# A change to a kernel

A Trainium2 kernel in raw Bass. Each change is traced through the code before it is run; then its result is given, and at the end why.

## The inputs

From the reference program:

~~~python
D_MODEL = 1024
BATCH = 1
SEQ = 1024
DEPTH = 2
NSA_HEADS = 8
NSA_KV_HEADS = 2
NSA_GROUP = NSA_HEADS // NSA_KV_HEADS
NSA_HEAD_DIM = 64
NSA_BRANCHES = 3
CMP_BLOCK = 32
CMP_STRIDE = 16
CMP_HIDDEN = 128
SEL_BLOCK = 64
SEL_TOPN = 8
WINDOW = 512
NSA_Q_BLOCK = 64
FORCE_BONUS = 1000.0
GLA_HEADS = 4
GLA_DK = 64
GLA_DV = 128
GLA_GATE_RANK = 16
GLA_TAU = 16.0
GLA_CHUNK = 64
MLA_HEADS = 16
MLA_NOPE = 64
MLA_ROPE = 32
MLA_V = 64
MLA_Q_LORA = 384
MLA_KV_LORA = 256
ROPE_THETA = 10000.0
ATTN_Q_BLOCK = 128
NORM_EPS = 1e-5
NEG_INF = -1e30
DEEPNORM_ALPHA = (2 * DEPTH) ** 0.25
DEEPNORM_BETA = (8 * DEPTH) ** -0.25
N_EVEN = (DEPTH + 1) // 2
N_ODD = DEPTH // 2
NSA_Q_W = NSA_HEADS * NSA_HEAD_DIM
NSA_KV_W = NSA_BRANCHES * 2 * NSA_KV_HEADS * NSA_HEAD_DIM
NSA_GATE_W = NSA_BRANCHES * NSA_HEADS
GLA_QK_W = GLA_HEADS * GLA_DK
GLA_V_W = GLA_HEADS * GLA_DV
EVEN_SPLITS = (NSA_Q_W, NSA_KV_W, NSA_GATE_W, NSA_Q_W, GLA_QK_W, GLA_QK_W, GLA_V_W, GLA_GATE_RANK, GLA_V_W)
def setup_inputs(seed: int = 0) -> dict:
    key = jax.random.key(seed)
    ks = jax.random.split(key, 19)
    def nrm(k, shape, scale):
        return jax.random.normal(k, shape, jnp.float32) * scale
    E, O = N_EVEN, N_ODD
    return {
        "x": nrm(ks[0], (BATCH, SEQ, D_MODEL), 1.0),
        "e_w_in": nrm(ks[1], (E, D_MODEL, EVEN_IN_W), D_MODEL ** -0.5),
        "e_cmp_pe": nrm(ks[2], (E, 2, CMP_BLOCK, NSA_HEAD_DIM), 0.02),
        "e_cmp_w1": nrm(ks[3], (E, 2, CMP_BLOCK * NSA_HEAD_DIM, CMP_HIDDEN), (CMP_BLOCK * NSA_HEAD_DIM) ** -0.5),
        "e_cmp_w2": nrm(ks[4], (E, 2, CMP_HIDDEN, NSA_HEAD_DIM), CMP_HIDDEN ** -0.5),
        "e_gla_w_gate": nrm(ks[5], (E, GLA_GATE_RANK, GLA_QK_W), GLA_GATE_RANK ** -0.5),
        "e_gla_b_gate": nrm(ks[6], (E, GLA_QK_W), 0.1),
        "e_gla_norm": 1.0 + nrm(ks[7], (E, GLA_DV), 0.02),
        "e_w_out": nrm(ks[8], (E, EVEN_OUT_W, D_MODEL), EVEN_OUT_W ** -0.5 * DEEPNORM_BETA),
        "e_ln_g": 1.0 + nrm(ks[9], (E, D_MODEL), 0.02),
        "e_ln_b": nrm(ks[10], (E, D_MODEL), 0.02),
        "o_w_in": nrm(ks[11], (O, D_MODEL, ODD_IN_W), D_MODEL ** -0.5),
        "o_q_norm": 1.0 + nrm(ks[12], (O, MLA_Q_LORA), 0.02),
        "o_w_uq": nrm(ks[13], (O, MLA_Q_LORA, MLA_HEADS * (MLA_NOPE + MLA_ROPE)), MLA_Q_LORA ** -0.5),
        "o_kv_norm": 1.0 + nrm(ks[14], (O, MLA_KV_LORA), 0.02),
        "o_w_ukv": nrm(ks[15], (O, MLA_KV_LORA, MLA_HEADS * (MLA_NOPE + MLA_V)), MLA_KV_LORA ** -0.5),
        "o_w_out": nrm(ks[16], (O, MLA_Z_W, D_MODEL), MLA_Z_W ** -0.5 * DEEPNORM_BETA),
        "o_ln_g": 1.0 + nrm(ks[17], (O, D_MODEL), 0.02),
        "o_ln_b": nrm(ks[18], (O, D_MODEL), 0.02),
    }
def setup_inputs(seed=0):
    import zlib
    import numpy as np
    out = dict(_drawn_inputs(seed))
    spreads = {}
    factors = {'e_cmp_pe': 8.0,
     'e_gla_w_gate': 3.61,
     'e_gla_b_gate': 8.0,
     'e_gla_norm': 8.0,
     'e_ln_g': 2.85,
     'e_ln_b': 2.861,
     'o_q_norm': 8.0,
     'o_kv_norm': 8.0,
     'o_ln_g': 2.877,
     'o_ln_b': 2.903}
    for name, (base, spread) in spreads.items():
        noise = np.random.default_rng([zlib.crc32(name.encode()), seed]).standard_normal(out[name].shape)
        drawn = base * np.exp(spread * noise) if base else spread * noise
        out[name] = __import__('jax').numpy.asarray(drawn.astype(out[name].dtype))
    for name, factor in factors.items():
        out[name] = (out[name] * factor).astype(out[name].dtype)
    return out
~~~

## The kernel

This version passes the check below. Parts that the changes do not touch are left out, as marked.

~~~python
from contextlib import ExitStack
import numpy as np
import concourse.bass as bass
from concourse import mybir
F32 = mybir.dt.float32
F32R = mybir.dt.float32r
BF16 = mybir.dt.bfloat16
ALU = mybir.AluOpType
ACT = mybir.ActivationFunctionType
AX = mybir.AxisListType
P = 128
SEQ = 1024
DM = 1024
TT = SEQ // P
KT = DM // P
CW = 512
# ... lines 17 to 35 left out
def positive_wait(eng, sem, value):
    if isinstance(value, int) and value <= 0:
        return
    eng.wait_ge(sem, value)
# ... lines 40 to 59 left out
    def sb(self, name, shape, dt=F32):
        return self.ctx.enter_context(self.nc.sbuf_tensor(f"{self.tag}_{name}", shape, dt))
# ... lines 62 to 67 left out
def project(core, tag, w_dram, runs, xh, xl, x_raw_dram=None):
    nc = core.nc
    sp = Space(nc, tag)
# ... lines 71 to 91 left out
        before = None
# ... lines 93 to 120 left out
    with nc.Block(f"{tag}_blk") as block:
# ... lines 122 to 138 left out
                for t in range(TT):
                    sync.wait_ge(silu_ready, 8 * silu_at[c] + t + 1)
                    sync.dma_start(run["silu"](t), so[:, t % 4, :]).then_inc(spilled[t % 4], 16)
            each_chunk(sync, load, spill)
            if silu_at:
                for s in range(4):
                    sync.wait_ge(spilled[s], 16 * (TT // 4) * len(silu_at))
        @block.scalar
        def _(act):
            def hi(run, c, i, ks):
                w = run["width"]
                for k in ks:
                    if with_x(c):
                        act.wait_ge(x_in[k % 2], 16 * (k // 2 + 1))
                        nc.scalar.activation(xh[:, k, :], xraw[:, k % 2, :], ACT.Copy).then_inc(xh_ready, 1)
                    act.wait_ge(raw_in[k % RAW], 16 * (c * (KT // RAW) + k // RAW + 1))
                    wait_split_slot(act, c, k)
                    nc.scalar.activation(wh[:, k % WR, 0:w], raw[:, k % RAW, 0:w], ACT.Copy).then_inc(hi_ready, 1)
            def silus(run, c):
                for t in range(TT):
                    act.wait_ge(acc_ready, 8 * c + t + 1)
                    positive_wait(act, spilled[t % 4], 16 * (2 * silu_at[c] + t // 4))
                    nc.scalar.activation(so[:, t % 4, :], ps[:, t, :], ACT.Silu).then_inc(silu_ready, 1)
            each_chunk(act, hi, silus)
        @block.gpsimd
        def _(pool):
            def lo(run, c, i, ks):
                w = run["width"]
                for k in ks:
                    pool.wait_ge(hi_ready, 8 * c + k + 1)
                    nc.gpsimd.tensor_tensor(wl[:, k % WR, 0:w], raw[:, k % RAW, 0:w],
                                            wh[:, k % WR, 0:w].bitcast(F32), ALU.subtract).then_inc(lo_ready, 1)
            each_chunk(pool, lo)
        @block.tensor
        def _(pe):
            def chunk(run, c, i, ks):
                w = run["width"]
                for k in ks:
                    slot = k % WR
                    pe.wait_ge(lo_ready, 8 * c + k + 1)
                    if with_x(c):
                        pe.wait_ge(xl_ready, k + 1)
                    for t in range(TT):
                        if k == 0:
                            wait_bank(pe, c, t)
                        if run["kind"] == "ch":
                            ct, th = t // 2, t % 2
                            ws = (wh[:, slot, ct * P:(ct + 1) * P], wl[:, slot, ct * P:(ct + 1) * P])
                            xs = (xh[:, k, th * CW:(th + 1) * CW], xl[:, k, th * CW:(th + 1) * CW])
                            last = mm3(pe, ps[:, t, :], ws, xs, k == 0, k == KT - 1)
                        else:
                            xs = (xh[:, k, t * P:(t + 1) * P], xl[:, k, t * P:(t + 1) * P])
                            ws = (wh[:, slot, 0:w], wl[:, slot, 0:w])
                            last = mm3(pe, ps[:, t, 0:w], xs, ws, k == 0, k == KT - 1)
                        if k == KT - 1:
                            last.then_inc(acc_ready, 1)
                    if k < KT - 1:
                        last.then_inc(slice_used, 1)
            each_chunk(pe, chunk)
        @block.vector
        def _(dve):
            def x_lo(run, c, i, ks):
                if with_x(c):
                    for k in ks:
                        dve.wait_ge(xh_ready, k + 1)
                        nc.vector.tensor_tensor(xl[:, k, :], xraw[:, k % 2, :], xh[:, k, :].bitcast(F32),
                                                ALU.subtract).then_inc(xl_ready, 1)
                if "silu" not in run and KT - 1 in ks:
                    for t in range(TT):
                        dve.wait_ge(acc_ready, 8 * c + t + 1)
                        dst, src = run["move"](ps, i, t)
                        nc.vector.tensor_copy(dst, src).then_inc(bank_free, 1)
            each_chunk(dve, x_lo)
    sp.close()
def gla(core, ch, mix, gv, og_dram, gate_dram):
    nc, d = core.nc, core.d
    sp = Space(nc, "gla")
    wg = sp.sb("w_gate", [17, 2 * P])
    ident = sp.sb("ident", [P, P])
    trisuf = sp.sb("tri_suffix", [P, 2 * P])
# ... lines 219 to 227 stand in the diff
    qd = sp.sb("q_d", [P, 2, 2, P])
    kd = sp.sb("k_d", [P, 2, GLA_H, P])
    kk = sp.sb("k_k", [P, 2, 2, P])
    kks = sp.sb("k_k_tok", [P, 2, 2 * P])
    cmask = sp.sb("causal", [P, GLA_H, GC], mybir.dt.int32)
    atm = sp.sb("a_t_masked", [P, 2, GLA_H, GC])
    st = sp.sb("state", [P, 3, 2, 2 * P])
    sq = sp.sb("square", [P, P])
    ss = sp.sb("sum_sq", [P, 2, GLA_H])
    var = sp.sb("var", [P, 2, GLA_H])
    rstd = sp.sb("rstd", [P, 2, GLA_H])
    gz = sp.sb("silu_gz", [P, 2, CW])
    on = sp.sb("o_norm", [P, 2, CW])
    og = sp.sb("o_gated", [P, 2, CW])
    p_ga = sp.ps("ga_pre", [P, CW])
    p_b = sp.ps("cums", [P, 2, 2 * P])
    p_kk = sp.ps("kk_tok", [P, CW])
    p_a = sp.ps("a_t", [P, 2 * GLA_H, GC])[:, 0:GLA_H, :]
    p_o = [sp.ps(f"o{i}", [P, GLA_H, P]) for i in range(2)]
    p_u = [sp.ps(f"upd{i}", [P, 2, 2 * P]) for i in range(2)]
    S = lambda n: core.sem(f"gla_{n}")
    consts_in, gz_in = S("consts_in"), [S("gz_in0"), S("gz_in1")]
# ... lines 250 to 255 stand in the diff
    o_ready, upd_ready, state_ready = S("o_ready"), S("upd_ready"), S("state_ready")
    ss_ready, var_ready, rstd_ready = S("ss_ready"), S("var_ready"), S("rstd_ready")
    on_ready, og_ready = S("on_ready"), S("og_ready")
    og_out = [S("og_out0"), S("og_out1")]
    sq_done = S("sq_done")
    with nc.Block("gla_blk") as block:
        @block.sync
        def _(sync):
            sync.dma_start(wg[:, :], d["gla_wg"]).then_inc(consts_in, 16)
            sync.dma_start(ident[:, :], d["ident"]).then_inc(consts_in, 16)
            sync.dma_start(trisuf[:, :], d["tri_suffix"]).then_inc(consts_in, 16)
            sync.dma_start(gn[:, :], d["gla_norm"]).then_inc(consts_in, 16)
            sync.dma_start(cmask[:, :, :], d["gla_causal"]).then_inc(consts_in, 16)
            for i in range(2):
                sync.dma_start(gz[:, i, :], gate_dram[i, :, CW:2 * CW]).then_inc(gz_in[i], 16)
            for i in range(TT):
                sync.wait_ge(og_ready, i + 1)
                sync.dma_start(og_dram[i, :, :], og[:, i % 2, :]).then_inc(og_out[i % 2], 16)
                if i + 2 < TT:
                    sync.dma_start(gz[:, i % 2, :], gate_dram[i + 2, :, CW:2 * CW]).then_inc(gz_in[i % 2], 16)
            for s in range(2):
                sync.wait_ge(og_out[s], 16 * (TT // 2))
        @block.gpsimd
        def _(pool):
            nc.gpsimd.memset(ga_t[:, :], 1.0).then_inc(ones_ready, 1)
            nc.gpsimd.memset(neg_half[:, :], -0.5).then_inc(half_ready, 1)
            nc.gpsimd.memset(st[:, :, :, :], 0.0).then_inc(st_zero, 1)
            nc.gpsimd.memset(kd[:, :, :, :], 0.0).then_inc(st_zero, 1)
            nc.gpsimd.memset(atm[:, :, :, :], 0.0).then_inc(st_zero, 1)
            def power(i):
                if i == 0:
                    pool.wait_ge(half_ready, 1)
                pool.wait_ge(var_ready, i + 1)
                positive_wait(pool, on_ready, 4 * (i - 1))
                nc.gpsimd.tensor_tensor(rstd[:, i % 2, :], var[:, i % 2, :], neg_half[:, :],
                                        ALU.pow).then_inc(rstd_ready, 1)
            for i in range(TT):
                power(i)
        @block.tensor
        def _(pe):
            pe.wait_ge(consts_in, 80)
            for t in range(TT):
                positive_wait(pe, ga_ready, t - 1)
                pe.transpose((p_ga, p_kk)[t % 2][0:16, 0:P], mix[:, t, C_GA:C_GA + 16],
                             ident[:, :]).then_inc(ga_tr, 1)
# ... lines 301 to 313 stand in the diff
                positive_wait(pe, kks_ready, i)
                for p in range(2):
                    last = pe.transpose(p_kk[:, p * P:(p + 1) * P], kk[:, i % 2, p, :], ident[:, :])
                last.then_inc(kk_tr, 1)
            def scores(i):
                positive_wait(pe, atm_ready, i)
                for hf in range(2):
                    for h in range(GLA_H):
                        c = slice(GC * hf, GC * hf + GC)
                        last = pe.matmul(p_a[c, h, :], kd[:, i % 2, h, c], qd[:, i % 2, h // 2, c],
                                         start=True, stop=True, skip_group_check=True)
                last.then_inc(a_ready, 1)
            def products(i):
                o = p_o[i % 2]
                pe.wait_ge(kks_ready, i + 1)
                for hf in range(2):
                    n = 2 * i + hf
                    c = slice(GC * hf, GC * hf + GC)
                    positive_wait(pe, state_ready, 4 * (n - 1))
                    for p in range(2):
                        last = pe.matmul(p_u[n % 2][:, p, :], kks[c, i % 2, p * P:(p + 1) * P],
                                         gv[c, i, p * 2 * P:(p + 1) * 2 * P], start=True, stop=True)
                    last.then_inc(upd_ready, 1)
                pe.wait_ge(atm_ready, i + 1)
                positive_wait(pe, on_ready, 4 * (i - 1))
                for hf in range(2):
                    n = 2 * i + hf
                    c = slice(GC * hf, GC * hf + GC)
                    for h in range(GLA_H):
                        pe.matmul(o[c, h, :], atm[c, i % 2, h, :], gv[c, i, h * P:(h + 1) * P],
                                  start=h == 0, stop=False, skip_group_check=True)
                    positive_wait(pe, state_ready, 4 * n)
                    for p in range(2):
# ... lines 347 to 357 stand in the diff
                    sums(i + 1)
# ... lines 359 to 372 stand in the diff
                positive_wait(act, state_ready, 8 * (i - 1))
                b = p_b[:, :, 0:P]
                nc.scalar.activation(eb[:, i % 2], b, ACT.Exp).then_inc(exps_ready, 1)
                nc.scalar.activation(enb[:, i % 2], b, ACT.Exp, scale=-1.0).then_inc(exps_ready, 1)
                nc.scalar.activation(es[:, i % 2], p_b[:, :, P:2 * P], ACT.Exp).then_inc(exps_ready, 1)
            def copies(i):
                act.wait_ge(kk_tr, i + 1)
                positive_wait(act, upd_ready, 2 * (i - 1))
                nc.scalar.activation(kks[:, i % 2, :], p_kk[:, 0:2 * P], ACT.Copy).then_inc(kks_ready, 1)
            def squares(i):
                act.wait_ge(o_ready, i + 1)
                positive_wait(act, var_ready, i - 1)
                for h in range(GLA_H):
                    positive_wait(act, sq_done, GLA_H * i + h)
# ... lines 387 to 397 stand in the diff
                squares(i)
        @block.vector
        def _(dve):
            dve.wait_ge(ones_ready, 1)
            for t in range(TT):
# ... lines 403 to 414 stand in the diff
                positive_wait(dve, kk_tr, i - 1)
                tok = slice(i * P, (i + 1) * P)
                nc.vector.tensor_tensor(kk[:, i % 2], ch[:, T_GK:T_GK + 2, tok], es[:, i % 2],
                                        ALU.mult).then_inc(dec_ready, 1)
                for q in range(2):
                    r = slice(64 * q, 64 * q + 64)
                    nc.vector.tensor_tensor(kd[r, i % 2, q:GLA_H:2, :], ch[r, T_GK:T_GK + 2, tok], enb[r, i % 2],
                                            ALU.mult).then_inc(dec_ready, 1)
                nc.vector.scalar_tensor_tensor(out=qd[:, i % 2], in0=ch[:, T_GQ:T_GQ + 2, tok], scalar=64 ** -0.5,
                                               in1=eb[:, i % 2], op0=ALU.mult, op1=ALU.mult).then_inc(dec_ready, 1)
            def causal(i):
                dve.wait_ge(a_ready, i + 1)
                positive_wait(dve, o_ready, i - 1)
                nc.vector.copy_predicated(atm[:, i % 2], cmask[:, :, :], p_a[:, :, :]).then_inc(atm_ready, 1)
            def state(i):
                for hf in range(2):
                    n = 2 * i + hf
                    dve.wait_ge(upd_ready, n + 1)
                    positive_wait(dve, o_ready, i)
                    positive_wait(dve, state_ready, 4 * n)
                    for p in range(2):
                        for q in range(2):
                            r = slice(64 * q, 64 * q + 64)
                            dec = eb[r, i % 2, p, GC * hf + GC - 1:GC * hf + GC]
                            nc.vector.scalar_tensor_tensor(
                                out=st[r, (n + 1) % 3, p, q * P:(q + 1) * P],
                                in0=st[r, n % 3, p, q * P:(q + 1) * P], scalar=dec,
                                in1=p_u[n % 2][r, p, q * P:(q + 1) * P], op0=ALU.mult, op1=ALU.add).then_inc(state_ready, 1)
            def norm(i):
                dve.wait_ge(sq_done, GLA_H * (i + 1))
                positive_wait(dve, rstd_ready, i - 1)
                nc.vector.tensor_scalar(var[:, i % 2, :], ss[:, i % 2, :], 1.0 / P, EPS, ALU.mult, ALU.add).then_inc(var_ready, 1)
                dve.wait_ge(rstd_ready, i + 1)
                positive_wait(dve, og_ready, i - 1)
                for h in range(GLA_H):
                    nc.vector.scalar_tensor_tensor(out=on[:, i % 2, h * P:(h + 1) * P], in0=p_o[i % 2][:, h, :],
                                                   scalar=rstd[:, i % 2, h:h + 1], in1=gn[:, :],
                                                   op0=ALU.mult, op1=ALU.mult).then_inc(on_ready, 1)
                dve.wait_ge(on_ready, 4 * (i + 1))
                dve.wait_ge(gz_in[i % 2], 16 * (i // 2 + 1))
                positive_wait(dve, og_out[i % 2], 16 * (i // 2))
                nc.vector.tensor_tensor(og[:, i % 2, :], on[:, i % 2, :], gz[:, i % 2, :], ALU.mult).then_inc(og_ready, 1)
            dve.wait_ge(st_zero, 3)
            dve.wait_ge(consts_in, 80)
            log_gate(0)
            decayed(0)
            for i in range(TT):
                if i + 1 < TT:
                    log_gate(i + 1)
                causal(i)
                state(i)
                if i + 1 < TT:
                    decayed(i + 1)
                norm(i)
    sp.close()
def over(ap, n):
    return ap.unsqueeze(2).broadcast_to([ap.shape[0], ap.shape[1], n])
def compressed(core, ch, mix, gates, onsa, seln):
    nc, d = core.nc, core.d
    sp = Space(nc, "cmp")
    ident = sp.sb("ident", [P, P])
    w1 = sp.sb("w1", [P, 2, CMP_BLOCK // 2, P])
    kz = sp.sb("kv_two_tokens", [P, 2, 3, SEQ])
    w2 = sp.sb("w2", [P, 2, DH])
    bias = sp.sb("alibi_window", [P, 8, 120])
    ovl = sp.sb("overlap", [P, 2 * NSEL])
    valid = sp.sb("valid", [P, 4, 2, NSEL])
    force = sp.sb("force", [P, 4, 2, NSEL])
    hin = sp.sb("h_in", [P, 4, NCMP])
    hex_ = sp.sb("h_exp", [P, 4, NCMP])
    hs = sp.sb("h_silu", [P, 4, NCMP])
    kc = sp.sb("k_cmp", [P, P])
    vc = sp.sb("v_cmp", [P, P])
    s = sp.sb("scores", [P, 2, 8, NCMP])
    pr = sp.sb("probs", [P, 2, 8, NCMP])
    prn = sp.sb("probs_n", [P, 2, 8, NCMP])
    mx = sp.sb("row_max", [P, 2, 8])
    mf = sp.sb("row_max_floor", [P, 2, 8])
    sm = sp.sb("row_sum", [P, 2, 8])
    sf = sp.sb("row_sum_floor", [P, 2, 8])
# ... lines 495 to 504 left out
    S = lambda n: core.sem(f"cmp_{n}")
# ... lines 506 to 516 left out
    with nc.Block("cmp_blk") as block:
        @block.sync
        def _(sync):
# ... lines 520 to 522 left out
            for dst, name in ((ident, "ident"), (w2, "cmp_w2"), (bias, "cmp_bias"),
# ... lines 524 to 592 left out
        def _(act):
# ... lines 594 to 597 left out
            nc.scalar.activation(gates[:, :, :], mix[:, :, C_GATE:C_GATE + 24], ACT.Exp, scale=-1.0).then_inc(gexp_ready, 1)
            act.wait_ge(hin_ready, 2)
            nc.scalar.activation(hex_[:, :, 0:N_CMP], hin[:, :, 0:N_CMP], ACT.Exp, scale=-1.0).then_inc(hexp_ready, 1)
# ... lines 601 to 605 left out
            for i in range(TT):
                act.wait_ge(sub_ready, i + 1)
                positive_wait(act, pn_ready, i - 1)
                nc.scalar.activation(pr[:, i % 2], s[:, i % 2], ACT.Exp).then_inc(p_ready, 1)
# ... lines 610 to 613 left out
        def _(dve):
# ... lines 615 to 619 left out
            nc.vector.tensor_scalar(gates[:, :, :], gates[:, :, :], 1.0, None, ALU.add).then_inc(gate_step, 1)
            dve.wait_ge(gate_step, 1)
            nc.vector.reciprocal(gates[:, :, :], gates[:, :, :]).then_inc(gate_step, 1)
# ... lines 623 to 642 left out
            def soft(i):
# ... lines 644 to 646 left out
                nc.vector.tensor_tensor(s[:, b], p_h[b][:, :].rearrange("p (a b) -> p a b", a=8),
                                        bias[:, :, 56 - 8 * i:56 - 8 * i + NCMP], ALU.add).then_inc(sb_ready, 1)
# ... lines 649 to 653 left out
                nc.vector.tensor_tensor(s[:, b], s[:, b], over(mf[:, b], NCMP), ALU.subtract).then_inc(sub_ready, 1)
# ... lines 655 to 665 left out
            def result(i):
# ... lines 667 to 669 left out
                nc.vector.tensor_tensor(onsa[:, i, :].rearrange("p (a b) -> p a b", a=8),
                                        p_h[3][:, :].rearrange("p (a b) -> p a b", a=8),
                                        over(gates[:, i, 0:8], DH), ALU.mult).then_inc(o_used, 1)
# ... lines 673 to 744 left out
class Softmax:
    def __init__(self, core, sp, tag, sched):
        self.core, self.nc, self.sched = core, core.nc, sched
# ... lines 748 to 757 left out
        S = lambda n: core.sem(f"{tag}_{n}")
# ... lines 759 to 791 left out
    def exp(self, act, it, s):
# ... lines 793 to 798 left out
        self.nc.scalar.activation(self.p[:, s % 4, 0:w], self.p_s[s % 2][:, 0:w], ACT.Exp,
                                  bias=self.nmx[:, s % 8:s % 8 + 1],
# ... lines 801 to 813 left out
    def lo(self, dve, it, m):
        sc, (s, b0, nb) = self.sched, self.sched.chunks[m]
        dve.wait_ge(self.hi_done, sc.m * it + m + 1)
        self.nc.vector.tensor_tensor(self.ptl[:, m % 4, 0:nb * P], self.p_t[m % 2][:, 0:nb * P],
                                     self.pth[:, m % 4, 0:nb * P].bitcast(F32), ALU.subtract).then_inc(self.lo_done, 1)
# ... lines 819 to 827 left out
def nsa_attention(core, ch, mix, gates, onsa, seln):
    nc, d = core.nc, core.d
    sp = Space(nc, "nsa2")
# ... lines 831 to 846 left out
    for br in range(2):
        for n in range(TT):
            for g, i in ((0, TT - 1 - n), (1, n)):
                lo = 0 if br == 0 else max(0, i - WIN_TILES)
                steps.append(dict(i=i, g=g, br=br, lo=lo, hi=i + 1, q=q[g], k=k[br], bias=bias_of(g, br),
# ... lines 852 to 855 left out
    S = lambda n: core.sem(f"nsa2_{n}")
# ... lines 857 to 867 left out
    with nc.Block("nsa2_blk") as block:
# ... lines 869 to 881 left out
        def _(pool):
# ... lines 883 to 887 left out
            def prepare(j):
                pool.wait_ge(q_hi[0], j + 1)
                nc.gpsimd.tensor_tensor(q[0][1][0:64, :].unsqueeze(1), ch[0:64, bass.ds(j, 1), :],
                                        q[0][0][0:64, :].bitcast(F32).unsqueeze(1), ALU.subtract).then_inc(q_lo[0], 1)
# ... lines 892 to 901 left out
        def _(pe):
# ... lines 903 to 905 left out
            def scores(j, s):
# ... lines 907 to 914 left out
                for c in range(0, w, CW):
# ... lines 916 to 918 left out
                    pe.matmul(out, st["bias"](tok), erow[:, keys], start=True, stop=False)
# ... lines 920 to 962 left out
        def _(dve):
            for br in range(2):
                nc.vector.tensor_scalar(kf[:, br, :], ch[:, T_KS + br, :], DH ** -0.5, None, ALU.mult).then_inc(kf_ready, 1)
            for br in range(2):
                dve.wait_ge(kv_hi, br + 1)
                nc.vector.tensor_tensor(k[br][1][:, :], kf[:, br, :], k[br][0][:, :].bitcast(F32),
                                        ALU.subtract).then_inc(kv_lo, 1)
            def prepare(j):
                dve.wait_ge(q_hi[1], j + 1)
                nc.vector.tensor_tensor(q[1][1][64:P, :].unsqueeze(1), ch[64:P, bass.ds(j, 1), :],
                                        q[1][0][64:P, :].bitcast(F32).unsqueeze(1), ALU.subtract).then_inc(q_lo[1], 1)
            prepare(0)
            dve.wait_ge(kv_hi, 3)
            nc.vector.tensor_tensor(v_parts[:, :, :, 1], v_mix, v_parts[:, :, :, 0].bitcast(F32),
                                    ALU.subtract).then_inc(kv_lo, 1)
            def out_step(j, m, s):
# ... lines 979 to 982 left out
                dve_gate = gates[:, i, bass.ds(2 * j + col, 1)]
# ... lines 984 to 1001 left out
def close_layer(core, tag, o_of, gate_of, extra_of, w_dram, res_dram, gb_dram, xh=None, xl=None, out_of=None):
    nc, d = core.nc, core.d
    sp = Space(nc, tag)
# ... lines 1005 to 1026 left out
    S = lambda n: core.sem(f"{tag}_{n}")
# ... lines 1028 to 1039 left out
    with nc.Block(f"{tag}_blk") as block:
# ... lines 1041 to 1073 left out
        def _(pool):
            nc.gpsimd.memset(nh[:, :], -0.5).then_inc(half_ready, 1)
            for k in range(0, KT, 2):
                pool.wait_ge(w_hi, k + 1)
                nc.gpsimd.tensor_tensor(wl[:, k, :], w_raw[:, k % RAW, :], wh[:, k, :].bitcast(F32),
                                        ALU.subtract).then_inc(w_lo[0], 1)
# ... lines 1080 to 1162 left out
        def _(dve):
# ... lines 1164 to 1167 left out
            def lo_o(i):
                positive_wait(dve, y_ready, i - 1)
                for hf in range(2):
                    dve.wait_ge(hi_done, 2 * i + hf + 1)
                    ks = slice(4 * hf, 4 * hf + 4)
                    nc.vector.tensor_tensor(otl[:, i % 2, ks, :], p_t[hf][:, :].rearrange("p (a b) -> p a b", a=4),
                                            oth[:, i % 2, ks, :].bitcast(F32), ALU.subtract).then_inc(lo_done, 1)
            def lo_x(i):
                for hf in range(2):
                    dve.wait_ge(x_hi, 2 * i + hf + 1)
                    ks, tok = slice(4 * hf, 4 * hf + 4), slice(i * P, (i + 1) * P)
                    nc.vector.tensor_tensor(xl[:, ks, tok], p_x[hf][:, :].rearrange("p (a b) -> p a b", a=4),
                                            xh[:, ks, tok].bitcast(F32), ALU.subtract).then_inc(x_lo, 1)
            def layer_norm(i):
# ... lines 1182 to 1194 left out
                nc.vector.tensor_scalar(z[:, b, :], z[:, b, :], mv[:, 0:1], rstd[:, 0:1], ALU.subtract,
                                        ALU.mult).then_inc(zn_ready, 1)
            def lo_w(k):
                dve.wait_ge(w_hi, k + 1)
                nc.vector.tensor_tensor(wl[:, k, :], w_raw[:, k % RAW, :], wh[:, k, :].bitcast(F32),
                                        ALU.subtract).then_inc(w_lo[1], 1)
# ... lines 1201 to 1220 left out
def latents(core, lat, cqh, cql, ckh, ckl, k_bufs):
    nc, d = core.nc, core.d
    sp = Space(nc, "lat")
# ... lines 1224 to 1238 left out
    S = lambda n: core.sem(f"lat_{n}")
# ... lines 1240 to 1242 left out
    with nc.Block("lat_blk") as block:
# ... lines 1244 to 1291 left out
        def _(dve):
# ... lines 1293 to 1298 left out
            for c in range(2):
                nc.vector.tensor_tensor(kr[:, :, 0, c, :], t1[:, 2 * c], t1[:, 2 * c + 1],
                                        ALU.subtract if c == 0 else ALU.add).then_inc(rope_step, 1)
# ... lines 1302 to 1315 left out
            for n, (half, kb) in enumerate(((1, k_bufs[0]), (0, k_bufs[1]))):
                r = slice(64 * half, 64 * half + 64)
                dve.wait_ge(r_hi, n + 1)
                nc.vector.tensor_tensor(kb[1][r, :], p_r[r, :], kb[0][r, :].bitcast(F32), ALU.subtract).then_inc(r_lo, 1)
            for i in range(TT):
# ... lines 1321 to 1323 left out
                for c, (hi, lo, ps, w, nt) in enumerate(((cqh, cql, p_q, QL, QT), (ckh, ckl, p_k, KVL, KVT))):
                    dve.wait_ge(c_hi, 2 * i + c + 1)
                    nc.vector.tensor_tensor(lo[:, :, tok], ps[i % 2][:, 0:w].rearrange("p (a b) -> p a b", a=nt),
                                            hi[:, :, tok].bitcast(F32), ALU.subtract).then_inc(c_lo, 1)
    sp.close()
def mla_attention(core, cq, ck, kb, o_all):
    nc, d = core.nc, core.d
    sp = Space(nc, "mla")
# ... lines 1332 to 1352 left out
    S = lambda n: core.sem(f"mla_{n}")
# ... lines 1354 to 1361 left out
    with nc.Block("mla_blk") as block:
# ... lines 1363 to 1375 left out
        def _(pool):
            def w_split(n):
                pool.wait_ge(w_hi, n + 1)
                nc.gpsimd.tensor_tensor(wl[:, :], w_raw[:, :], wh[:, :].bitcast(F32), ALU.subtract).then_inc(w_lo, 1)
            def q_split(n):
                for h in range(2):
                    pool.wait_ge(q_hi, 2 * n + h + 1)
                    nc.gpsimd.tensor_tensor(q[h][1][:, :], qf[:, h, :], q[h][0][:, :].bitcast(F32),
                                            ALU.subtract).then_inc(q_lo, 1)
# ... lines 1385 to 1487 left out
        def _(dve):
            dve.wait_ge(consts_in, 64)
            def projected(n, i):
# ... lines 1491 to 1496 left out
                if i == 2:
                    for h in range(2):
                        r = slice(64 * h, 64 * h + 64)
                        dve.wait_ge(kv_hi, 3 * n + h + 1)
                        ins = nc.vector.tensor_tensor(kb[h][1][r, :], ps[r, :], kb[h][0][r, :].bitcast(F32), ALU.subtract)
                else:
                    dve.wait_ge(kv_hi, 3 * n + 3)
                    ins = nc.vector.tensor_tensor(v_parts[:, :, :, 1], ps[:, :].rearrange("p (t h d) -> p t h d", t=TT, h=2),
                                                  v_parts[:, :, :, 0].bitcast(F32), ALU.subtract)
# ... lines 1506 to 1526 left out
def build(nc, dram, out, stop_after=None):
    core = Core(nc, dram)
# ... lines 1529 to 1537 left out
    gates = region[:, TT * CW:TT * (CW + 24)].rearrange("p (t c) -> p t c", t=TT)
# ... lines 1539 to 1565 left out
    compressed(core, ch, mix, gates, onsa, seln)
    nsa_attention(core, ch, mix, gates, onsa, seln)
# ... lines 1568 to 1600 left out
def dump(core, out, tiles, drams=(), tag=""):
# ... lines 1602 to 1716 left out
~~~

## The check

Each version is built for the chip and then run in the instruction-level simulator with its race detector on. The run must end, and the outputs must be finite and agree with the reference within bounds. A version can fail by a data race, a semaphore race, a deadlock, NaN or inf, wrong values, a read of memory that it has not written, or a refusal by the build. The simulator fills memory that was never written with NaN and refuses most reads of bytes that still belong to an earlier tile.

## Change 1, to the kernel above

~~~diff
--- before.py
+++ after.py
@@ -219,9 +219,8 @@
     gn = sp.sb("norm_g", [P, P])
     ga_t = sp.sb("ga_t", [17, SEQ])
     neg_half = sp.sb("neg_half", [P, GLA_H])
-    nabs = sp.sb("exp_neg_abs", [P, 2, 2 * P])
-    lnv = sp.sb("softplus", [P, 2, 2 * P])
-    lg = sp.sb("log_a", [P, 2, 2 * P])
+    nabs = sp.sb("softplus", [P, TT, 2 * P])
+    lg = sp.sb("log_a", [P, TT, 2 * P])
     eb = sp.sb("exp_b", [P, 2, 2, P])
     enb = sp.sb("exp_neg_b", [P, 2, 2, P])
     es = sp.sb("exp_suffix", [P, 2, 2, P])
@@ -250,6 +249,7 @@
     ones_ready, half_ready, st_zero = S("ones_ready"), S("half_ready"), S("state_zero")
     ga_tr, ga_ready, pre_ready = S("ga_transposed"), S("ga_ready"), S("pre_ready")
     nabs_ready, e_ready, ln_ready, lg_ready = S("nabs_ready"), S("e_ready"), S("ln_ready"), S("lg_ready")
+    min_ready = S("min_ready")
     b_ready, exps_ready, dec_ready = S("b_ready"), S("exps_ready"), S("decayed_ready")
     kk_tr, kks_ready = S("kk_transposed"), S("kks_ready")
     a_ready, atm_ready = S("a_ready"), S("atm_ready")
@@ -301,13 +301,13 @@
             def gates(i):
                 if i == 0:
                     pe.wait_ge(ga_ready, TT)
-                positive_wait(pe, lg_ready, i)
-                pe.matmul(p_ga[:, 0:2 * P], ga_t[:, i * P:(i + 1) * P], wg[:, :], start=True, stop=True).then_inc(pre_ready, 1)
+                positive_wait(pe, min_ready, i - 1)
+                pe.matmul((p_ga, p_kk)[i % 2][:, 0:2 * P], ga_t[:, i * P:(i + 1) * P], wg[:, :], start=True, stop=True).then_inc(pre_ready, 1)
             def sums(i):
                 pe.wait_ge(lg_ready, i + 1)
                 positive_wait(pe, exps_ready, 3 * i)
                 for p in range(2):
-                    last = pe.matmul(p_b[:, p, :], lg[:, i % 2, p * P:(p + 1) * P], trisuf[:, :], start=True, stop=True)
+                    last = pe.matmul(p_b[:, p, :], lg[:, i, p * P:(p + 1) * P], trisuf[:, :], start=True, stop=True)
                 last.then_inc(b_ready, 1)
             def turn_kk(i):
                 pe.wait_ge(dec_ready, 4 * i + 4)
@@ -347,11 +347,10 @@
                         last = pe.matmul(o[c, 2 * p:2 * p + 2, :], qd[:, i % 2, p, c], st[:, n % 3, p, :],
                                          start=False, stop=p == 1, skip_group_check=True)
                 last.then_inc(o_ready, 1)
-            gates(0)
+            for i in range(TT):
+                gates(i)
             sums(0)
             for i in range(TT):
-                if i + 1 < TT:
-                    gates(i + 1)
                 turn_kk(i)
                 scores(i)
                 if i + 1 < TT:
@@ -359,14 +358,13 @@
                 products(i)
         @block.scalar
         def _(act):
-            def softplus(i):
+            for i in range(TT):
                 act.wait_ge(pre_ready, i + 1)
-                nc.scalar.activation(nabs[:, i % 2, :], p_ga[:, 0:2 * P], ACT.Abs).then_inc(nabs_ready, 1)
-                act.wait_ge(nabs_ready, i + 1)
-                nc.scalar.activation(nabs[:, i % 2, :], nabs[:, i % 2, :], ACT.Exp, scale=-1.0).then_inc(e_ready, 1)
-                act.wait_ge(e_ready, i + 1)
-                positive_wait(act, lg_ready, i - 1)
-                nc.scalar.activation(lnv[:, i % 2, :], nabs[:, i % 2, :], ACT.Ln, bias=1.0).then_inc(ln_ready, 1)
+                nc.scalar.activation(nabs[:, i, :], (p_ga, p_kk)[i % 2][:, 0:2 * P], ACT.Abs).then_inc(nabs_ready, 1)
+            act.wait_ge(nabs_ready, TT)
+            nc.scalar.activation(nabs[:, :, :], nabs[:, :, :], ACT.Exp, scale=-1.0).then_inc(e_ready, 1)
+            act.wait_ge(e_ready, 1)
+            nc.scalar.activation(nabs[:, :, :], nabs[:, :, :], ACT.Ln, bias=1.0).then_inc(ln_ready, 1)
             def decays(i):
                 act.wait_ge(b_ready, i + 1)
                 positive_wait(act, dec_ready, 4 * (i - 1))
@@ -387,11 +385,8 @@
                     ins = nc.scalar.activation(sq[:, :], p_o[i % 2][:, h, :], ACT.Square,
                                                accum_out=ss[:, i % 2, h:h + 1])
                     ins.then_inc(sq_done, 1)
-            softplus(0)
             decays(0)
             for i in range(TT):
-                if i + 1 < TT:
-                    softplus(i + 1)
                 copies(i)
                 if i + 1 < TT:
                     decays(i + 1)
@@ -403,12 +398,15 @@
                 dve.wait_ge(ga_tr, t + 1)
                 nc.vector.tensor_copy(ga_t[0:16, t * P:(t + 1) * P],
                                       (p_ga, p_kk)[t % 2][0:16, 0:P]).then_inc(ga_ready, 1)
+            for i in range(TT):
+                dve.wait_ge(nabs_ready, i + 1)
+                nc.vector.tensor_scalar(lg[:, i, :], (p_ga, p_kk)[i % 2][:, 0:2 * P], 0.0, None,
+                                        ALU.min).then_inc(min_ready, 1)
             def log_gate(i):
-                dve.wait_ge(pre_ready, i + 1)
-                dve.wait_ge(ln_ready, i + 1)
-                positive_wait(dve, b_ready, i - 1)
-                nc.vector.scalar_tensor_tensor(out=lg[:, i % 2, :], in0=p_ga[:, 0:2 * P], scalar=0.0,
-                                               in1=lnv[:, i % 2, :], op0=ALU.min, op1=ALU.subtract).then_inc(lg_ready, 1)
+                if i == 0:
+                    dve.wait_ge(min_ready, TT)
+                    dve.wait_ge(ln_ready, 1)
+                nc.vector.tensor_tensor(lg[:, i, :], lg[:, i, :], nabs[:, i, :], ALU.subtract).then_inc(lg_ready, 1)
             def decayed(i):
                 dve.wait_ge(exps_ready, 3 * i + 3)
                 positive_wait(dve, o_ready, i - 1)
~~~

### Trace

1. The diff, hunk by hunk.
   - Tiles: `nabs` and `lg` grow from 2 slots to `[P, TT, 2 * P]`, and `lnv` is removed.
   - Semaphores: `min_ready` is added.
   - PE: `gates(i)` alternates `p_ga` and `p_kk`, waits on `min_ready` instead of `lg_ready`, and all eight calls move before `sums(0)`. `sums` reads `lg[:, i]`.
   - ACT: `softplus` becomes eight Abs, one Exp and one Ln, all before `decays(0)`.
   - DVE: eight `ALU.min` instructions write `lg` from PSUM. `log_gate` becomes an in-place subtraction of `nabs`, without the `b_ready` and `pre_ready` waits.

2. Space. Before, three tiles of 2·256·4 = 2048 bytes make 6144. After, two of 8192 make 16384, a growth of 10240 bytes per partition. Summing the printed gla tiles gives about 62 KB. The printed `compressed` tiles already make about 63 KB (`kz` 24576, `w1` 16384, `s`, `pr` and `prn` 12288, the rest smaller), with more left out. The resident tiles of `build` are left out, so the total cannot be formed. Nothing printed shows an overflow, and a sibling phase of at least this size is known to fit beside `ch` and `mix`. Some uncertainty remains.

3. Does `gates` overwrite a bank still being read? PE issues `positive_wait(pe, min_ready, i - 1)`.
   - Trips 0 and 1 have no `min_ready` wait. `pe.wait_ge(ga_ready, TT)` at trip 0 means that all eight DVE copies out of both banks have finished, and PE's own transposes precede those copies.
   - Trip 2 writes `p_ga` after `min_ready >= 1`, so min(0) is done. min(0) came after `dve.wait_ge(nabs_ready, 1)`, so Abs(0) is done as well.
   - Trip 5 writes `p_kk` after `min_ready >= 4`, so min(3) is done.
   - Trip 7 needs 6, so min(5) is done.
   
   Both readers of the old contents are ordered by one wait.

4. Can two engines touch one bank at once? The Trainium skill's PSUM page says that any two engines on one bank and quadrant collide, reads against reads included. Abs(i) and min(i) read the same bank, but min(i) waits for `nabs_ready >= i + 1`. While min(i) reads bank i%2, Abs(i+1) and `gates(i+1)` use the other bank. Abs(i+2) needs `pre_ready >= i + 3`, and that matmul needs `min_ready >= i + 1`. For i = 3: min(3) on `p_kk`, Abs(4) on `p_ga`, and `gates(5)` held until `min_ready` is 4. The pairs remain apart.

5. Is `p_kk` free when `turn_kk(0)` takes it? Its `kks_ready` wait is for 0 and is skipped. It does wait for `dec_ready >= 4`, which DVE reaches only after `log_gate(0)` has waited for `min_ready >= 8`. Thus min(7), the last read of `p_kk`, is complete, and Abs(7) before it. `p_ga` is not used afterwards.

6. The ACT chain. Abs(0..7) write eight separate slots. `act.wait_ge(nabs_ready, TT)` precedes the in-place Exp over 2048 elements per partition, all of them written. `act.wait_ge(e_ready, 1)` precedes the in-place Ln, so each same-engine dependency has its semaphore. DVE reads no `nabs` byte before `ln_ready >= 1`. The remaining waits on `e_ready` and `ln_ready` use 1, matching one increment each. No consumer keeps an old i + 1 count for them.

7. The DVE chain. min(i) writes `lg[:, i, :]`, and `log_gate(i)` reads and writes the same slot. The Vector page warns that DRAIN does not make a same-engine read-after-write safe. `if i == 0: dve.wait_ge(min_ready, TT)` requires all eight completions before the first subtraction, and later slots are covered by that same wait. Does the in-place subtraction overtake a PE read? Each slot is written by min once and by `log_gate` once, and PE reads slot i only after `lg_ready >= i + 1`. No slot is reused, so the dropped `b_ready` wait has no hazard left to guard.

8. Legality. `tensor_scalar` has one PSUM input and an fp32 SBUF output. `tensor_tensor` has two SBUF inputs, both from partition 0, hence one quadrant. The matmul output is 256 fp32 columns, 1024 bytes of a 2 KiB bank. Its start and stop flags are both set, so the bank's earlier bits do not matter. The ACT operand of 2048 elements is within SBUF's 64K.

9. Did a removed wait also guard something else?
   - ACT lost `pre_ready` and `lg_ready` in the loop. `decays(i)` still reads `p_b` behind `b_ready >= i + 1`, and reuses `eb`, `enb` and `es` behind `dec_ready >= 4 * (i - 1)` and `state_ready >= 8 * (i - 1)`. `copies` keeps `kk_tr` and `upd_ready`. `squares` keeps `o_ready` and `var_ready`.
   - DVE lost `pre_ready` and `b_ready`. `decayed(i)` keeps `exps_ready`, `o_ready` and `kk_tr` for its own slots; o_ready i − 1 covers the reads of `qd` and `kd` two trips back.
   - PE lost the in-loop `lg_ready >= i`. `sums` has its own `lg_ready >= i + 1` and `exps_ready >= 3 * i`.

10. Deadlock. The early cycle is `gates(i)` → Abs(i) → min(i) → `gates(i+2)`. `gates(0)` and `gates(1)` need only `ga_ready`, so it starts. After min(7), ACT runs Exp and Ln, DVE reaches `log_gate(0)`, and PE stands at `sums(0)` waiting for `lg_ready` 1, which follows. ACT `decays(0)` gets `b_ready` 1, DVE `decayed(0)` gets `exps_ready` 3, and `turn_kk(0)` gets `dec_ready` 4. In the middle trip i = 3, `sums(4)` needs `lg_ready` 5, given by `log_gate(4)` before `causal(3)`, and `exps_ready` 12 from `decays(3)`. At i = 7 no further sums are issued. The `st_zero` and DVE `consts_in` waits depend only on Pool and DMA, and placing them after the min loop adds no cycle.

11. Values. The result is min(x, 0) − ln(1 + exp(−|x|)), the same expression as the old `scalar_tensor_tensor` gave, with the same fp32 operations. Exp of −|x| lies between 0 and 1, so Ln takes an argument between 1 and 2 and stays finite.

12. Semaphores. `min_ready` is incremented by DVE only, up to 8, and is one more hardware semaphore. The body of `core.sem` is left out, so the kernel's total cannot be counted. Within the phase no increment is ambiguous.

13. Weighing: no ordering fault was found. The riskiest new access is PE's reuse of `p_kk` and `p_ga` across `gates`, closed by `positive_wait(pe, min_ready, i - 1)` together with `dve.wait_ge(nabs_ready, i + 1)`. The remaining doubt is the 10240 bytes and the one semaphore against totals that are not printed. The forecast is that the version passes.

Verdict before the run: it passes the check (chance of passing: 91 in 100).

### Result

The version passed the check.

## Why change 1 passed

A near version failed with a data race:

~~~text
PsumBankConflict: PSUM bank conflict (core 0): Activation READ(gla_ps_ga_pre) and the earlier DVE READ(gla_ps_ga_pre) both use PSUM bank 0, partitions 0-31, and nothing orders them: the earlier instruction is DVE instruction #57 and engine Activation is only synchronized with DVE instructions through #56.
[cut]
~~~

From that version to this one:

~~~diff
--- before.py
+++ after.py
@@ -302,5 +302,4 @@
                 if i == 0:
                     pe.wait_ge(ga_ready, TT)
-                positive_wait(pe, nabs_ready, i - 1)
                 positive_wait(pe, min_ready, i - 1)
                 pe.matmul((p_ga, p_kk)[i % 2][:, 0:2 * P], ga_t[:, i * P:(i + 1) * P], wg[:, :], start=True, stop=True).then_inc(pre_ready, 1)
@@ -401,5 +400,5 @@
                                       (p_ga, p_kk)[t % 2][0:16, 0:P]).then_inc(ga_ready, 1)
             for i in range(TT):
-                dve.wait_ge(pre_ready, i + 1)
+                dve.wait_ge(nabs_ready, i + 1)
                 nc.vector.tensor_scalar(lg[:, i, :], (p_ga, p_kk)[i % 2][:, 0:2 * P], 0.0, None,
                                         ALU.min).then_inc(min_ready, 1)
~~~

The weak place is the shared PSUM bank: ACT's Abs(i) and DVE's min(i) both read `(p_ga, p_kk)[i % 2]`. `dve.wait_ge(nabs_ready, i + 1)` keeps them apart, because min(i) cannot start until Abs(i) has completed.

In the near version DVE waited only for `pre_ready, i + 1`, the same matmul completion that releases Abs(i). Nothing then ordered the two reads. The message names an Activation read and a DVE read of `gla_ps_ga_pre` in bank 0, with ACT synchronized with DVE only through #56. DVE #57 is therefore likely a min on `p_ga`, probably min(0) against Abs(0); the message gives no trip.

The extra PE wait `positive_wait(pe, nabs_ready, i - 1)` in that version guarded only reuse of a bank by the next matmul, so it could not separate two readers of the same contents. Here it can go: `min_ready >= i - 1` means min(i - 2) is done, and that min itself waited for Abs(i - 2).

The deciding rule is in the message and in the Trainium skill's page on PSUM, which agree: two engines on one bank and quadrant at once collide, reads against reads included. Across trips, Abs(i + 2) cannot reach the bank before min(i) ends, since its matmul needs `min_ready >= i + 1`.

On a chip. No chip run of this version is shown, and a pass in the simulator leaves that open.

The trace in hindsight. The forecast was right. Step 4 decided it: it asked whether the two readers of one bank could overlap and closed that with `nabs_ready >= i + 1`, the line whose absence failed the near version. Step 3 rightly showed that one PE wait covers both readers.

One clause in step 10 is wrong: "After min(7), ACT runs Exp and Ln". Exp waits for `nabs_ready` to reach TT, so for Abs(7), and nothing holds it until min(7); the step's conclusion stands. Step 2's "known to fit" rested on left-out residents (`gla` also takes `gv`, which `compressed` does not), and step 12 rested on the left-out `core.sem`. The pass settles both doubts for the build: the 10240 added bytes and the extra semaphore fit.

To carry over. When a change makes two engines read one PSUM bank and quadrant after the same matmul, check that one reader waits for the other's completion; a shared wait on the matmul, or a later wait on the bank's next writer, does not order the two reads.
